# A change to a kernel

A Trainium2 kernel in raw Bass. Each change is traced through the code before it is run; then its result is given, and at the end why.

## The inputs

From the reference program:

~~~python
D_MODEL = 1024
BATCH = 1
SEQ = 256
DEPTH = 1
CHUNK = 64
HEAD_DIM = 64
N_RWKV_HEADS = 8
N_FOX_HEADS = 8
D_RWKV = N_RWKV_HEADS * HEAD_DIM
D_FOX = N_FOX_HEADS * HEAD_DIM
D_MIX = D_RWKV + D_FOX
DECAY_LORA = 64
AAA_LORA = 64
GATE_LORA = 128
R_OFF = 0
K_OFF = D_RWKV
V_OFF = 2 * D_RWKV
WD_OFF = 3 * D_RWKV
AD_OFF = WD_OFF + DECAY_LORA
GD_OFF = AD_OFF + AAA_LORA
RWKV_COLS = GD_OFF + GATE_LORA
FOX_COLS = 4 * D_FOX + N_FOX_HEADS
D_IN = RWKV_COLS + FOX_COLS
Q_BLOCK = 128
N_EXPERTS = 32
TOP_K = 4
D_EXPERT = D_MODEL
SWIGLU_ALPHA = 1.702
SWIGLU_LIMIT = 7.0
EXPERT_BLOCK = 256
NORM_EPS = 1e-6
GN_EPS = 64e-5
N_MOD = 6
kernel_name = 'hybrid_rwkv7_fox_moe_adaln_block'
_drawn_inputs = setup_inputs
def setup_inputs(seed: int = 0):
    key = jax.random.key(seed)
    ks = jax.random.split(key, 32)
    f32 = jnp.float32
    L = DEPTH
    nrm = lambda k, shape, s: jax.random.normal(k, shape, f32) * s
    gain = lambda k, shape: 1.0 + 0.05 * jax.random.normal(k, shape, f32)
    return {
        'x': nrm(ks[0], (BATCH, SEQ, D_MODEL), 1.0),
        'c': nrm(ks[1], (BATCH, D_MODEL), 1.0),
        'w_ada': nrm(ks[2], (L, D_MODEL, N_MOD * D_MODEL), D_MODEL ** -0.5),
        'b_ada': nrm(ks[3], (L, N_MOD * D_MODEL), 0.02),
        'norm1_g': gain(ks[4], (L, D_MODEL)),
        'w_in': nrm(ks[5], (L, D_MODEL, D_IN), D_MODEL ** -0.5),
        'mu_shift': jax.random.uniform(ks[6], (L, RWKV_COLS), f32),
        'w0': jax.random.uniform(ks[7], (L, D_RWKV), f32, -6.0, -1.0),
        'w2': nrm(ks[8], (L, DECAY_LORA, D_RWKV), 0.5 * DECAY_LORA ** -0.5),
        'a0': nrm(ks[9], (L, D_RWKV), 0.5),
        'a2': nrm(ks[10], (L, AAA_LORA, D_RWKV), AAA_LORA ** -0.5),
        'g2': nrm(ks[11], (L, GATE_LORA, D_RWKV), GATE_LORA ** -0.5),
        'k_k': 0.85 + nrm(ks[12], (L, D_RWKV), 0.05),
        'k_a': gain(ks[13], (L, D_RWKV)),
        'r_k': nrm(ks[14], (L, N_RWKV_HEADS, HEAD_DIM), 0.1),
        'gn_w': gain(ks[15], (L, D_RWKV)),
        'gn_b': nrm(ks[16], (L, D_RWKV), 0.02),
        'b_f': jax.random.uniform(ks[17], (L, N_FOX_HEADS), f32, 1.0, 5.0),
        'q_norm_g': gain(ks[18], (L, HEAD_DIM)),
        'k_norm_g': gain(ks[19], (L, HEAD_DIM)),
        'o_norm_g': gain(ks[20], (L, HEAD_DIM)),
        'w_out': nrm(ks[21], (L, D_MIX, D_MODEL), D_MIX ** -0.5),
        'norm2_g': gain(ks[22], (L, D_MODEL)),
        'w_router': nrm(ks[23], (L, D_MODEL, N_EXPERTS), D_MODEL ** -0.5),
        'b_router': nrm(ks[24], (L, N_EXPERTS), 0.01),
        'w_gate_up': nrm(ks[25], (L, N_EXPERTS, D_MODEL, 2 * D_EXPERT), D_MODEL ** -0.5),
        'b_gate_up': nrm(ks[26], (L, N_EXPERTS, 2 * D_EXPERT), 0.02),
        'w_down': nrm(ks[27], (L, N_EXPERTS, D_EXPERT, D_MODEL), D_EXPERT ** -0.5),
        'b_down': nrm(ks[28], (L, N_EXPERTS, D_MODEL), 0.02),
        'final_g': gain(ks[29], (D_MODEL,)),
    }
def setup_inputs(seed=0):
    import zlib
    import numpy as np
    out = dict(_drawn_inputs(seed))
    spreads = {}
    factors = {'gn_w': 2.972,
     'gn_b': 4.077,
     'q_norm_g': 4.365,
     'k_norm_g': 4.3,
     'b_router': 3.106,
     'b_gate_up': 6.822,
     'b_down': 8.0}
    for name, (base, spread) in spreads.items():
        noise = np.random.default_rng([zlib.crc32(name.encode()), seed]).standard_normal(out[name].shape)
        drawn = base * np.exp(spread * noise) if base else spread * noise
        out[name] = jnp.asarray(drawn.astype(out[name].dtype))
    for name, factor in factors.items():
        out[name] = (out[name] * factor).astype(out[name].dtype)
    return out
~~~

## The kernel

This version passes the check below. Parts that the changes do not touch are left out, as marked.

~~~python
import concourse.bass as bass
from concourse import mybir
from contextlib import ExitStack
F32 = mybir.dt.float32
F32R = mybir.dt.float32r
BF16 = mybir.dt.bfloat16
I32 = mybir.dt.int32
I8 = mybir.dt.int8
U32 = mybir.dt.uint32
ALU = mybir.AluOpType
ACT = mybir.ActivationFunctionType
AX = mybir.AxisListType
P = 128
D = 1024
KT = D // P
T = 256
TT = T // P
# ... lines 18 to 24 left out
NE = 32
TOPK = 4
CT = 4
CAP = P // CT
NQ = D // CT
MAXB = T // CAP
TABLES = 7
KSTEPS = 4
NI = NE + T * TOPK // CAP
# ... lines 34 to 40 left out
BLK = 64
# ... lines 42 to 63 left out
def build(nc, x, c, w_ada, b_ada, norm1_g, w_in, mu_shift, w0, w2, a0, a2, g2, k_k, k_a, r_k, gn_w,
# ... lines 65 to 67 left out
    with ctx:
        sems = {}
        def S(name):
            if name not in sems:
                sems[name] = ctx.enter_context(nc.semaphore(name))
            return sems[name]
        def place(name, shape, dt, offset):
            n = {I8: 1, BF16: 2}.get(dt, 4)
            for d in shape[1:]:
                n *= d
            assert offset + n <= nc.sbuf_usable_end, (name, offset + n - nc.sbuf_usable_end)
            return nc.alloc_sbuf_tensor_at(name, list(shape), dt, offset=offset), offset + (n + 31) // 32 * 32
        class Region:
            def __init__(self, offset):
                self.at = offset
            def __call__(self, name, shape, dt=F32):
                t, self.at = place(name, shape, dt, self.at)
                return t
        both = Region((nc.sbuf_base + 63) // 64 * 64)
        raw = both("raw", [P, RING, KT, NC])
        ident = both("ident", [P, P])
        items = both("items", [1, NI + 3], I32)
        n_items = both("n_items", [1, 2], I32)
        last_item = both("last_item", [1, NE], I32)
        first_item = both("first_item", [1, NE + 1], I32)
        hback = place("hback", [P, P], F32, both.at)[0]
        pos = both("pos", [P, TT, NE])
        gates = both("gates", [P, TT, NE])
        slots = both("slots", [P, CAP])
        shT = both("shT", [P, 2, CT])
        base = both.at
        SLOT = 4096
        moe = Region(base + 17 * SLOT)
        aT = moe("aT", [P, 4, 2, CAP])
        gated = moe("gated", [P, 4, 2, CAP])
        sig = gated
        ups = moe("ups", [P, 4, 2, CAP])
        evy = moe("evy", [P, NQ])
        assert moe.at <= base + 18 * SLOT
        moe = Region(base + 18 * SLOT)
        xT = moe("xT", [P, 2, CT, CAP])
# ... lines 109 to 125 stand in the diff
        scat = moe("scat", [P, T])
        onehot = moe("onehot", [P, TT, CAP])
        bias_i = moe("bias_i", [P, 4, 4])
        late = moe.at
        spare = moe("spare", [P, 1])
        ones = moe("ones", [P, P])
        order = place("order", [1, NE], I32, moe.at)[0]
        hsum = moe("hsum", [P, CAP])
        dn2 = [place(f"dn2_{u}", [P, n], F32, base + at * SLOT)[0] for u, at, n in ((0, 19, 4 * D), (2, 25, 2 * D))]
        def at_slot(n, name, shape, dt=F32, off=0):
            return place(name, shape, dt, base + n * SLOT + off)[0]
# ... lines 137 to 191 left out
        LR = place("LR", [P, NU, 4, P], F32, ring_at + 4 * KT * NC * 4)[0]
        t_at = ring_at + SRING * KT * NC * 4
        Td = place("Td", [P, NU, BLK], F32, t_at)[0]
        TdT = place("TdT", [P, NU, BLK], F32, t_at + 4096)[0]
        XT_ = place("XT_", [P, 2, GU8 * BLK], F32, t_at + 12288)[0]
        tail = Region(base + 25 * SLOT)
# ... lines 198 to 207 left out
        csw = tail("csw", [P, KT, CAP])
        selm = tail("selm", [P, 3 * CT])
# ... lines 210 to 222 left out
        assert tail.at <= late, tail.at - late
# ... lines 224 to 232 left out
        shrow = at_slot(9, "shrow", [CT, 2 * P])
# ... lines 234 to 243 left out
        rt = Region(base + 17 * SLOT)
        brt = rt("brt", [P, NE])
        logits = rt("logits", [P, TT, NE + TOPK])
        others = rt("others", [P, TT, NE + TOPK])
        top8 = rt("top8", [P, TT, 8])
        texp = rt("texp", [P, TT, NE])
        tsum = rt("tsum", [P, TT])
        shprod = rt("shprod", [P, KT, NE])
        sel = rt("sel", [P, TT, NE])
        nblk = rt("nblk", [P, NE])
        ends = rt("ends", [P, NE + 1])
        stri = rt("stri", [P, P])
# ... lines 256 to 261 stand in the diff
        shcol = rt("shcol", [P, KT])
        shw = rt("shw", [P, NE])
        rs2 = rt("rs2", [P, 2])
        assert rt.at <= base + 18 * SLOT
        x1q = at_slot(16, "x1q", [P, NC], off=2048)
        gate2 = at_slot(8, "gate2", [P, D])
        yo = at_slot(4, "yo", [P, TT, D])
# ... lines 269 to 308 left out
        def gu_src(e, v):
            return gu_view[bass.ds(e, 1), :, v:v + 1, :].rearrange("e p v n -> (e p) (v n)")
        def gu_half(e, u):
            return gu_view[bass.ds(e, 1), :, u // 2:u // 2 + 1, u % 2 * 2 * D:(u % 2 + 1) * 2 * D].rearrange("e p v n -> (e p) (v n)")
        def dn_src(e, u, n=1):
            return dn_view[bass.ds(e, 1), :, u // 2:u // 2 + 1, u % 2 * 2 * D:(u % 2 + n) * 2 * D].rearrange("e p a n -> (e p) (a n)")
# ... lines 315 to 346 left out
        def pairs(b, at=0):
            return slice(at + b, at + NC, 4)
# ... lines 349 to 356 left out
        def _(sp):
# ... lines 358 to 404 left out
            for u in (7, 4, 5, 6, 2):
                if u == 2:
                    sp.wait_ge(S("gate2_ready"), 1)
                sp.wait_ge(*free[u])
                load_gu_half(sp, 1, u, 1)
            sp.wait_ge(S("items_ready"), 2)
# ... lines 411 to 414 left out
            def expert_at(n):
                return sp.value_load(order[0:1, n], min_val=0, max_val=NE - 1)
# ... lines 417 to 421 left out
            before = sp.value_load(last_item[0:1, 0:1], min_val=0, max_val=NI)
            next_gu(2, before, 0)
            sp.wait_ge(S("items_ready"), TABLES)
            with sp.Fori(1, NE // 2 - 1) as q:
                for p in range(2):
                    n = 2 * q + p
                    before = sp.value_load(last_item[0:1, bass.ds(n - 2, 1)], min_val=0, max_val=NI)
                    next_dn(expert_at(bass.ds(n, 1)), before, p)
                    before = sp.value_load(last_item[0:1, bass.ds(n - 1, 1)], min_val=0, max_val=NI)
                    next_gu(expert_at(bass.ds(n + 1, 1)), before, 1 - p)
            before = sp.value_load(last_item[0:1, NE - 4:NE - 3], min_val=0, max_val=NI)
            next_dn(expert_at(slice(NE - 2, NE - 1)), before, 0)
            before = sp.value_load(last_item[0:1, NE - 3:NE - 2], min_val=0, max_val=NI)
# ... lines 435 to 437 left out
            before = sp.value_load(last_item[0:1, NE - 2:NE - 1], min_val=0, max_val=NI)
# ... lines 439 to 446 left out
        def _(pool):
            made = [0]
            def step(ins):
                made[0] += 1
                ins.then_inc(S("pool_step"), 1)
                pool.wait_ge(S("pool_step"), made[0])
            g = nc.gpsimd
            def keep(t, pattern, base_, mult, op=ALU.is_ge, fill=0.0):
                step(g.affine_select(out=t, in_=t, compare_op=op, fill=fill, base=base_,
                                     pattern=pattern, channel_multiplier=mult))
            step(g.memset(ident[:, :], 0.0))
            keep(ident[:, :], [[-1, P]], 0, 1, ALU.not_equal, 1.0)
            step(g.memset(csw[:, :, :], 0.0))
            step(g.memset(selm[:, :], 0.0))
            g.memset(ones[:, :], 1.0).then_inc(S("consts"), 1)
# ... lines 462 to 468 left out
            keep(causal[:, :], [[-1, P]], 0, 1, ALU.is_ge, -1e30)
            for half in range(2):
                rows = slice(half * HD, half * HD + HD)
                step(g.tensor_copy(hsum[:, half:half + 1], blk[:, half * HD:half * HD + 1]))
                step(g.tensor_copy(identd[rows, :], ident[rows, rows]))
            step(g.memset(hsum[:, 2:CAP], 0.0))
            step(g.tensor_scalar(center[:, :], blk[:, :], -1.0 / HD, None, ALU.mult))
            g.tensor_tensor(center[:, :], center[:, :], ident[:, :], ALU.add).then_inc(S("consts"), 1)
# ... lines 477 to 489 left out
            g.iota(slots[:, :], pattern=[[1, CAP]], base=1, channel_multiplier=0,
                   allow_small_or_imprecise_dtypes=True).then_inc(S("consts"), 1)
# ... lines 492 to 494 left out
            for t in (Td, TdT):
                g.tensor_copy(t[:, :, :], identd[:, :].unsqueeze(1).to_broadcast([P, NU, BLK])).then_inc(S("T_ident"), 1)
# ... lines 497 to 501 left out
            for part in range(4):
                hs = slice(2 * part, 2 * part + 2)
                mask = causal[:, :].unsqueeze(1).to_broadcast([P, 2, P])
# ... lines 505 to 515 left out
            g.memset(zero[:, :], 0.0).then_inc(S("consts"), 1)
# ... lines 517 to 524 left out
            for n, t in enumerate((gate1, scale2)):
                row = (0, 2)[n]
                pool.dma_start(t[:, :], mod_d[row * D:(row + 1) * D].partition_broadcast(P))\
# ... lines 528 to 535 left out
            for q in range(CT):
                half = q // 2
                pool.dma_start(bdn[q * NE:(q + 1) * NE, :], b_down[0][:, half * NC:(half + 1) * NC]).then_inc(S("late2_in"), 16)
            for q in range(CT):
                pool.dma_start(bgu[q * NE:(q + 1) * NE, :], b_gate_up[0][:, q * NC:(q + 1) * NC]).then_inc(S("late2_in"), 16)
            pool.dma_start(gate2[:, :], mod_d[3 * D:4 * D].partition_broadcast(P)).then_inc(S("late2_in"), 16)
            step(g.memset(stri[:, :], 1.0))
            keep(stri[:, :], [[1, P]], -1, -1)
            for q in range(CT):
                rows = slice(q * CAP, (q + 1) * CAP)
                step(g.iota(item_of[rows, :], pattern=[[CAP, 3]], base=-1, channel_multiplier=1,
                            allow_small_or_imprecise_dtypes=True))
                step(g.iota(seat_of[rows, :], pattern=[[0, 1]], base=-4, channel_multiplier=1,
# ... lines 549 to 555 stand in the diff
                for t in range(TT):
                    ins = g.tensor_tensor(gatehot[:, t, :, :], onehot[:, t, :].unsqueeze(1).to_broadcast([P, CT, CAP]),
# ... lines 558 to 567 stand in the diff
        def _(act_e):
            a = nc.scalar
            nrows = 0
            for name, src in (('c', c[0]), ('norm1_g', norm1_g[0]), ('mu_shift', mu_shift[0]), ('w0', w0[0]),
                              ('a0', a0[0]), ('k_k', k_k[0]), ('k_a', k_a[0]), ('gn_w', gn_w[0]),
                              ('gn_b', gn_b[0]), ('b_ada', b_ada[0, 0:2 * D])):
                n = src.shape[0] // P
                act_e.dma_start(rowv[ROW[name]:ROW[name] + n, :], src.rearrange("(r n) -> r n", n=P))\
# ... lines 576 to 781 left out
            a.activation(spare[:, :], ident[:, 0:1], ACT.Exp)
# ... lines 783 to 787 left out
            for half in range(2):
                pair = slice(2 * half, 2 * half + 2)
                i = a.activation(biasT[:, :, :, pair], bT[:, :, :, pair], ACT.Identity, bias=float(half))
            i.then_inc(S("biasT_ready"), 1)
# ... lines 792 to 794 left out
            def take_gu(i):
                act_e.wait_ge(S("gu_mm"), 8 * i + 8)
                act_e.wait_ge(S("turned"), i + 1)
# ... lines 798 to 806 left out
            def sigmoid(i):
                act_e.wait_ge(S("gate_ready"), i + 1)
                a.activation(sig[:, :, :, :], gated[:, :, :, :], ACT.Silu, scale=ALPHA).then_inc(S("sig_ready"), 1)
# ... lines 810 to 814 left out
            def last_slab(e, after):
                act_e.wait_ge(S("items_ready"), TABLES)
                following = act_e.value_load(order[0:1, e], min_val=0, max_val=NE - 1)
                act_e.wait_ge(S("dn_mm"), 4 * after)
                load_dn(act_e, following, 3, 0)
            act_e.wait_ge(S("moe_free"), 1)
            take_xg(0)
            act_e.wait_ge(S("gT_mm"), 1)
            a.activation(gT[:, :], bank[6][:, 0:T], ACT.Copy).then_inc(S("gT_ready"), 1)
            act_e.wait_ge(S("late2_in"), 16 * 10)
            for j in range(CT):
                rows = slice(j * CAP, (j + 1) * CAP)
                i = a.activation(gate2q[rows, :], gate2[rows, j * NQ:(j + 1) * NQ], ACT.Copy, scale=1.0 / ALPHA)
# ... lines 828 to 834 stand in the diff
                for p in range(2):
                    first, e = after, 2 * q + p
                    after = act_e.value_load(first_item[0:1, bass.ds(e + 1, 1)], min_val=1, max_val=NI)
                    with act_e.Fori(first, after) as i:
                        item(i)
                    last_slab(bass.ds(e + 1, 1), after)
            after = act_e.value_load(first_item[0:1, NE - 2:NE - 1], min_val=1, max_val=NI)
            for p in range(2):
                first = after
                after = act_e.value_load(first_item[0:1, NE - 1 + p:NE + p], min_val=1, max_val=NI)
# ... lines 845 to 848 left out
            a.activation(spare[:, :], ident[:, 0:1], ACT.Sqrt)
# ... lines 850 to 864 left out
        def _(dve):
            v = nc.vector
            made = [0]
            def step(ins):
                made[0] += 1
                ins.then_inc(S("dve_step"), 1)
                dve.wait_ge(S("dve_step"), made[0])
            def ts(out_, in_, s1, s2, op0, op1=None):
                return v.tensor_scalar(out_, in_, s1, s2, op0, op1) if op1 is not None \
                    else v.tensor_scalar(out_, in_, s1, None, op0)
            def stt(out_, in0, s, in1, op0, op1):
                return v.scalar_tensor_tensor(out=out_, in0=in0, scalar=s, in1=in1, op0=op0, op1=op1)
# ... lines 877 to 881 left out
            step(ts(colof('q_norm_g'), colof('q_norm_g'), HD ** -0.5, None, ALU.mult))
            dve.wait_ge(S("ss_ready"), TT)
            ts(ss[:, :], ss[:, :], 1.0 / D, NORM_EPS, ALU.mult, ALU.add).then_inc(S("ms_ready"), 1)
            dve.wait_ge(S("rms_ready"), 1)
            step(v.reciprocal(rs[:, :], rs[:, :]))
            for t in range(TT):
                ts(x_sb[:, t, :], x_sb[:, t, :], rs[:, t:t + 1], None, ALU.mult).then_inc(S("xn_ready"), 1)
            dve.wait_ge(S("csig"), 1)
            dve.wait_ge(S("consts"), 2)
            tt(csw[:, :, 0], csil[:, :], colof('c', 0, 8), ALU.mult).then_inc(S("csw_ready"), 1)
            v.tensor_reduce(sumsel[:, :], ident[:, :].rearrange("p (q c) -> p c q", q=CT)[:, 0:NROWS, :], AX.X,
                            ALU.add).then_inc(S("csw_ready"), 1)
            v.tensor_copy(selm[:, CT:2 * CT], ident[:, 0:P:CAP]).then_inc(S("csw_ready"), 1)
            dve.wait_ge(S("csw_ready"), 2)
            v.tensor_copy(hback[:, :].rearrange("p (h c) -> p h c", h=2),
                          sumsel[:, 0:2].unsqueeze(2).to_broadcast([P, 2, HD])).then_inc(S("hback_ready"), 1)
# ... lines 898 to 900 left out
            step(stt(modc[:, 8:16], modc[:, 8:16], 1.0, colof('norm1_g', 0, 8), ALU.add, ALU.mult))
            v.memset(ss[:, :], 0.0).then_inc(S("modc_ready"), 1)
            for k in range(4, KT):
                dve.wait_ge(S("xnT"), k // 2 + 1)
                ts(hT[:, k, :], bank[k // 2][:, (k % 2) * T:(k % 2) * T + T], modc[:, 8 + k:9 + k], modc[:, k:k + 1], ALU.mult, ALU.add)\
                    .then_inc(S("hT_rest"), 1)
            def shift(n, j):
# ... lines 908 to 913 left out
                for t, m in enumerate(tiles):
                    i = stt(dst[:, t, :], dtmp[:, t, :], colof('mu_shift', m), pz[:, m, 1:T + 1],
# ... lines 916 to 918 left out
            def inverse(t, cols, k):
                dve.wait_ge(S("hrms"), k)
                step(v.reciprocal(t[:, 0:cols], t[:, 0:cols]))
                v.memset(spare[:, :], 0.0).then_inc(S("inv_ready"), 1)
            def pairs_of(b):
                return bank[b][:, :].rearrange("p (m t) -> p m t", m=2)
            dve.wait_ge(S("consts"), 3)
            shift(0, 3)
            dve.wait_ge(S("lora_ev"), 2)
            step(ts(logd[:, :, :], logd[:, :, :], -EXPM05, None, ALU.mult))
# ... lines 929 to 936 left out
            tt(d1c, cumc, cumc[:, :, HD - 1:HD].to_broadcast([P, NF * TT, P]), ALU.subtract)\
# ... lines 938 to 943 left out
            tt(dtmp[:, :, P:T], cum[:, :, 0:P], cum[:, :, P - 1:P].to_broadcast([P, NF, P]), ALU.subtract)\
# ... lines 945 to 948 left out
            for m in range(NF):
                i = ts(kk_f[:, m, :], k_f[:, m, :], colof('k_k', m), None, ALU.mult)
# ... lines 951 to 953 left out
            for m in range(NF):
                i = ts(dtmp[:, m, :], a_f[:, m, :], -1.0, colof('k_a', m), ALU.add, ALU.mult)
            step(i)
            step(stt(k_f[:, :, :], dtmp[:, :, :], 1.0, k_f[:, :, :], ALU.add, ALU.mult))
            dve.wait_ge(S("sums_mm"), 1)
            ts(kinv[:, :], bank[2][:, 0:T], 1e-24, None, ALU.max).then_inc(S("hms"), 1)
            shift(2, 0)
            inverse(kinv, T, 1)
            for m in range(NF):
                i = stt(dtmp[:, m, :], r_f[:, m, :], colof('r_k', m), k_f[:, m, :], ALU.mult, ALU.mult)
# ... lines 964 to 976 left out
            stt(nBr[:, :, :, :].rearrange("p m c t -> p (m c t)"), b_f_[:, :, :].rearrange("p m t -> p (m t)"), -1.0,
# ... lines 978 to 986 left out
            stt(nBb[:, :, :], b_f_[:, :, 0:P], -1.0, logd[:, :, P:T], ALU.mult, ALU.mult)\
                .then_inc(S("tm_src"), 1)
            def take_lr(us):
                for u in us:
                    dve.wait_ge(S("lr_mm"), u + 1)
                    b = bank[4 + u % 4][:, :].rearrange("p (a b t) -> p a (b t)", a=2, b=2)
                    v.copy_predicated(LR[:, u, :, :].rearrange("p (a b) t -> p a (b t)", a=2),
                                      lrmask[:, :, :].rearrange("p b t -> p (b t)").unsqueeze(1)
                                      .to_broadcast([P, 2, 2 * P]), b).then_inc(S("lr_ev"), 1)
# ... lines 996 to 1004 left out
            for g in range(2):
                dve.wait_ge(S("nL_T"), g + 1)
                us = slice(8 * g, 8 * g + 8)
                v.copy_predicated(Td[:, us, :], levd[:, 0:1, :].to_broadcast([P, GU8, BLK]),
                                  bank[6 + g][:, :].rearrange("p (u t) -> p u t", u=GU8))
                for half in range(2):
                    rows, other = halves(half)
                    i = v.copy_predicated(TdT[other, us, :], levdT[other, 0:1, :].to_broadcast([HD, GU8, BLK]),
# ... lines 1013 to 1015 left out
            ts(qkinv[:, :], bank[5][:, :], 1.0 / HD, NORM_EPS, ALU.mult, ALU.add).then_inc(S("hms"), 1)
            inverse(qkinv, 2 * T, 2)
            def update(s):
# ... lines 1019 to 1021 left out
                if s < STEPS - 2:
                    v.copy_predicated(Td[:, us, :], levd[:, n:n + 1, :].to_broadcast([P, GU8, BLK]),
                                      bank[6][:, :].rearrange("p (u t) -> p u t", u=GU8))
                    v.copy_predicated(TdT[:, us, :], levdT[:, n:n + 1, :].to_broadcast([P, GU8, BLK]),
# ... lines 1026 to 1029 left out
            def norm_qk(n, name):
                w = pf[:, 4 * n:4 * n + 4, :]
                dve.wait_ge(S("sums_mm"), 9 + 2 * n)
                for t in range(2):
                    i = stt(w[:, t::2, :], w[:, t::2, :], colof(name), pairs_of(2 + t), ALU.mult, ALU.mult)
# ... lines 1035 to 1041 left out
            step(ts(ncum[:, :], fz[:, :], -1.0, None, ALU.mult))
# ... lines 1043 to 1045 left out
            step(stt(fz[:, :], fz[:, :], 0.0, ncum[:, :], ALU.min, ALU.subtract))
            v.tensor_tensor_scan(ncum[:, :], ones[0:NH, 0:1].to_broadcast([NH, T]), fz[:, :], 0.0,
# ... lines 1048 to 1050 left out
            for m in range(NF):
                i = stt(bonus[:, m, :], bonus[:, m, :], colof('gn_b', m), g_f[:, m, :], ALU.add, ALU.mult)
            step(i)
            def weigh(h):
                dve.wait_ge(S("s_mm"), h + 1)
                if h >= 2:
                    dve.wait_ge(S("pr_T"), h - 1)
                p_h = pr[:, h % 2, :]
                b = bank[h % 2]
                dve.wait_ge(S("tiles_ready"), h // 2 + 1)
                tt(p_h[:, 0:P], b[:, 0:P], cumm[:, h, :], ALU.add)
                tt(p_h[:, P:3 * P], b[:, P:3 * P], cumb[:, h, :], ALU.add).then_inc(S("s_ev"), 1)
                dve.wait_ge(S("s_ev"), h + 1)
                v.tensor_reduce(rmax[:, h % 2, 0:1], p_h[:, 0:P], AX.X, ALU.max)
                step(v.tensor_reduce(rmax[:, h % 2, 1:2], p_h[:, P:3 * P], AX.X, ALU.max))
                ts(rmax[:, h % 2, :], rmax[:, h % 2, :], -1.0, None, ALU.mult).then_inc(S("smax"), 1)
            def normalize(h):
# ... lines 1068 to 1070 left out
                ts(p_h[:, 0:P], p_h[:, 0:P], rinv[:, h % 2, 0:1], None, ALU.mult)
                ts(p_h[:, P:3 * P], p_h[:, P:3 * P], rinv[:, h % 2, 1:2], None, ALU.mult)\
                    .then_inc(S("pr_ready"), 1)
            for h in range(4):
                if h:
                    normalize(h - 1)
                weigh(h)
# ... lines 1078 to 1085 left out
            weigh(4)
            update(11)
            dve.wait_ge(S("ogate"), 1)
            step(ts(pf[:, 12:16, :], pf[:, 12:16, :], colof('o_norm_g'), None, ALU.mult))
            normalize(4)
            weigh(5)
# ... lines 1092 to 1095 left out
            weigh(6)
            dve.wait_ge(S("sums_mm"), 13)
            for m in range(NF):
                dve.wait_ge(S("ysq_ready"), m // 2 + 1)
                i = stt(yT[:, m, :], bank[(7, 4)[m // 2]][:, (m % 2) * T:(m % 2) * T + T], colof('gn_w', m), g_f[:, m, :],
# ... lines 1101 to 1104 left out
            ts(yinv[:, :], bank[6][:, 0:T], 1.0 / HD, GN_EPS, ALU.mult, ALU.add).then_inc(S("hms"), 1)
            inverse(yinv, T, 3)
            weigh(7)
# ... lines 1108 to 1119 left out
            ts(oinv[:, :], bank[0][:, 0:T], 1.0 / HD, NORM_EPS, ALU.mult, ALU.add).then_inc(S("hms"), 1)
# ... lines 1121 to 1130 left out
                dve.wait_ge(S("wo_mm"), n + 1)
                step(tt(xtmp[:, :], bank[WO_BANK[n]][:, :], gate1[:, cols], ALU.mult))
                tt(x1[:, t, cols], xtmp[:, :], x1[:, t, cols], ALU.add).then_inc(S("x1_ready"), 1)
                dve.wait_ge(S("x1_ready"), n + 1)
                tt(h2[t][:, cols], x1[:, t, cols], scale2[:, cols], ALU.mult).then_inc(S("h2p_ready"), 1)
                if n < 2:
                    dve.wait_ge(S("opened"), 2)
                    v.tensor_copy(bank[SUM_BANK[n]][:, :], x1[:, t, cols]).then_inc(S("x1_moved"), 1)
# ... lines 1139 to 1144 stand in the diff
            v.tensor_reduce(shw[:, :], shprod[:, :, :].rearrange("p k e -> p e k"), AX.X, ALU.add).then_inc(S("shw_ready"), 1)
            add_mix(1)
            add_mix(2)
            dve.wait_ge(S("ss_ready"), TT + 2)
            step(ts(ss2[:, 0:1], ss2[:, 0:1], 1.0 / D, NORM_EPS, ALU.mult, ALU.add))
            stt(ss2[:, 0:1], ss2[:, 1:2], 1.0 / D, ss2[:, 0:1], ALU.mult, ALU.add).then_inc(S("ms_ready"), 1)
            dve.wait_ge(S("late2_in"), 16 * 10)
            for half in range(2):
# ... lines 1153 to 1165 left out
            step(ts(ss2[:, 2:3], ss2[:, 2:3], 1.0 / D, NORM_EPS, ALU.mult, ALU.add))
            stt(ss2[:, 2:3], ss2[:, 3:4], 1.0 / D, ss2[:, 2:3], ALU.mult, ALU.add).then_inc(S("ms_ready"), 1)
# ... lines 1168 to 1171 left out
            for t in range(TT):
                i = stt(logits[:, t, 0:NE], bank[3][:, t * NE:(t + 1) * NE], rs2[:, t:t + 1], shw[:, :], ALU.mult, ALU.add)
# ... lines 1174 to 1181 left out
            tt(sel[:, :, :], others[:, :, 0:NE], logits[:, :, 0:NE], ALU.not_equal).then_inc(S("sel_ready"), 1)
            tt(texp[:, :, :], logits[:, :, 0:NE], top8[:, :, 0:1].to_broadcast([P, TT, NE]), ALU.subtract)\
                .then_inc(S("tdiff"), 1)
            v.memset(bias_i[:, :, :], 0.0).then_inc(S("moe_free"), 1)
            ranks = bank[2][:, 0:TT * NE].rearrange("p (t e) -> p t e", t=TT)
            dve.wait_ge(S("sel_ready"), 1)
            dve.wait_ge(S("rank_mm"), 1)
            step(stt(pos[:, :, 0:1], ranks[:, :, 0:1], 1.0, sel[:, :, 0:1], ALU.add, ALU.mult))
            for t in range(TT):
                i = ts(onehot[:, t, :], slots[:, :], pos[:, t, 0:1], None, ALU.is_equal)
            i.then_inc(S("onehot_ready"), 1)
            dve.wait_ge(S("texp_ready"), 1)
            step(tt(texp[:, :, :], texp[:, :, :], sel[:, :, :], ALU.mult))
            step(v.tensor_reduce(tsum[:, :], texp[:, :, :], AX.X, ALU.add))
            step(v.reciprocal(tsum[:, :], tsum[:, :]))
            tt(gates[:, :, :], texp[:, :, :], tsum[:, :].unsqueeze(2).to_broadcast([P, TT, NE]), ALU.mult)\
                .then_inc(S("sel_ready"), 1)
            dve.wait_ge(S("rank_mm"), 2)
            step(ts(nblk[:, :], bank[5][:, 2 * NE:3 * NE], 1.0, 15.25, ALU.max, ALU.add))
            step(ts(nblk[:, :], nblk[:, :], 1.0 / CAP, ROUND, ALU.mult, ALU.add))
            step(ts(nblk[:, :], nblk[:, :], -ROUND, None, ALU.add))
# ... lines 1203 to 1208 stand in the diff
            def take_xT(i):
                dve.wait_ge(S("xT_mm"), i + 1)
                tt(xT[:, :, :, :].rearrange("p b q c -> p (b q) c"),
                   bank[3][:, 0:T].rearrange("p (b q c) -> p (b q) c", b=2, q=CT),
# ... lines 1213 to 1254 stand in the diff
                    self.i, self.at = i, {}
                def step(self, name, ins):
                    self.at[name] = len(self.at) + 1
                    ins.then_inc(S("item_step"), 1)
                def wait(self, name):
                    dve.wait_ge(S("item_step"), self.i * K + self.at[name])
            def select(i):
                e_i = dve.value_load(items[0:1, bass.ds(i + 1, 1)], min_val=0, max_val=NE - 1)
                for t in range(TT):
                    ins = ts(onehot[:, t, :], slots[:, :], pos[:, t, bass.ds(e_i, 1)], None, ALU.is_equal)
                ins.then_inc(S("onehot_ready"), 1)
            def pick_tokens(i, body):
                body.step("slots", ts(slots[:, :], slots[:, :], float(CAP), None, ALU.add))
                body.wait("slots")
                dve.wait_ge(S("xg_mm"), i + 1)
                dve.wait_ge(S("gatehot_ready"), i + 1)
                select(i + 1)
            def pick_bias(i, body):
# ... lines 1273 to 1278 stand in the diff
                body.wait("bias")
                body.step("gate", tt(gated[:, :, :, :], turned[:, :, 0:2, :],
                                     bias_i[:, :, 0:2].unsqueeze(3).to_broadcast([P, 4, 2, CAP]), ALU.add))
                body.wait("gate")
                ts(gated[:, :, :, :], gated[:, :, :, :], LIMIT, None, ALU.min).then_inc(S("gate_ready"), 1)
                tt(ups[:, :, :, :], turned[:, :, 2:4, :],
                   bias_i[:, :, 2:4].unsqueeze(3).to_broadcast([P, 4, 2, CAP]), ALU.add).then_inc(S("tr_ev"), 1)
            def act(i, body):
                dve.wait_ge(S("tr_ev"), i + 2)
                body.step("clip", ts(ups[:, :, :, :], ups[:, :, :, :], 1.0 - LIMIT, 1.0 + LIMIT, ALU.max, ALU.min))
                dve.wait_ge(S("sig_ready"), i + 1)
                body.wait("clip")
                if not isinstance(i, int):
                    dve.wait_ge(S("dn_mm"), 4 * i)
                tt(aT[:, :, :, :], sig[:, :, :, :], ups[:, :, :, :], ALU.mult).then_inc(S("aT_ready"), 1)
            def take_y(i):
                dve.wait_ge(S("dn_mm"), 4 * i + 4)
# ... lines 1296 to 1305 stand in the diff
                take_xT(i + 1)
                assert len(body.at) == K
            n_it = dve.value_load(n_items[0:1, 0:1], min_val=0, max_val=NI - NE) + NE
            item(0)
            with dve.Fori(1, n_it) as i:
                item(i)
            take_y(n_it - 1)
            dve.wait_ge(S("end_in"), 16)
            dve.wait_ge(S("scattered"), n_it + 1)
            def mean(t):
                dve.wait_ge(S("ss_ready"), TT + 4 + 2 * t + 2)
                step(ts(ss3[:, 2 * t:2 * t + 1], ss3[:, 2 * t:2 * t + 1], 1.0 / D, NORM_EPS, ALU.mult, ALU.add))
                stt(ss3[:, 2 * t:2 * t + 1], ss3[:, 2 * t + 1:2 * t + 2], 1.0 / D, ss3[:, 2 * t:2 * t + 1], ALU.mult, ALU.add)\
# ... lines 1319 to 1322 left out
            def finish(n):
                t, cols = n // 2, slice(n % 2 * NC, (n % 2 + 1) * NC)
                dve.wait_ge(S("ss_ready"), TT + 5 + n)
                stt(yo[:, t, cols], bank[SUM_BANK[n]][:, :], rs3[:, t:t + 1], fg[:, cols], ALU.mult, ALU.mult)\
# ... lines 1327 to 1336 left out
        def _(pe):
            mm, tr = nc.tensor.matmul, nc.tensor.transpose
            pe.wait_ge(S("consts"), 1)
            pe.wait_ge(S("rows_in"), 16 * NROWDMA)
            tr(bank[5][:, 0:NROW], rowv[:, :], ident[0:NROW, 0:NROW]).then_inc(S("rowsT"), 1)
            def ada_rows(k, rows, b):
                for q in range(CT):
                    i = mm(bank[b][q * CAP:(q + 1) * CAP, :], csw[:, k, :], rows[:, q * NC:(q + 1) * NC],
                           start=k == 0, stop=k == KT - 1)
                i.then_inc(S("ada_used"), 1)
            def turn_x(pair):
                for k in (2 * pair, 2 * pair + 1):
                    for t in range(TT):
                        pe.wait_ge(S("xn_ready"), t + 1)
                        i = tr(bank[k // 2][:, (k % 2) * T + t * P:(k % 2) * T + (t + 1) * P],
                               x_sb[:, t, k * P:(k + 1) * P], ident[:, :])
# ... lines 1353 to 1360 left out
            for s in range(4):
                i = mm(bank[6][:, 4 * s:4 * s + 4], first4[:, s * P:(s + 1) * P], ident[:, 0:P:CAP], start=True, stop=True)
# ... lines 1363 to 1378 left out
            def head_sums(src, b, at=0):
                for m in range(NF):
                    i = mm(bank[b][m * CAP:(m + 1) * CAP, at:at + T], hsum[:, :], src[:, m, :], start=True, stop=True)
                i.then_inc(S("sums_mm"), 1)
            sent = [0]
            def back_heads(src, at, banks, before):
                for half in range(2):
                    for t in range(2):
                        m = 2 * half + t
                        rows = slice(m * CAP, (m + 1) * CAP)
                        i = mm(bank[banks[t]][:, half * T:half * T + T], hback[rows, :], src[rows, at:at + T],
# ... lines 1390 to 1419 left out
            pe.wait_ge(S("consts"), 3)
# ... lines 1421 to 1453 left out
            def turn_tm(n):
# ... lines 1455 to 1458 left out
                for m in range(NF):
                    i = tr(bank[b][:, m * P:(m + 1) * P], src[:, m, :], ident[:, :])
# ... lines 1461 to 1483 left out
            for g in range(2):
                for n in range(GU8):
                    for half in range(2):
                        rows = slice(half * HD, half * HD + HD)
                        i = mm(bank[6 + g][rows, n * BLK:(n + 1) * BLK], LR[rows, GU8 * g + n, 0, rows], ident[rows, rows],
# ... lines 1489 to 1510 left out
            def level_t(s):
# ... lines 1512 to 1514 left out
                for n in range(GU8):
                    u = GU8 * g + n
                    at = slice(n * BLK, (n + 1) * BLK)
                    if whole:
                        for half in range(2):
                            rows, other = halves(half)
                            mm(bank[6][rows, at], TdT[other, u, :], XT_[other, s % 2, at], start=True, stop=True)
                        for half in range(2):
                            other = halves(half)[1]
                            i = mm(bank[7][other, at], XT_[other, s % 2, at], TdT[other, u, :], start=True, stop=True)
                    else:
                        i = mm(bank[7][0:HD, at], XT_[0:HD, s % 2, at], TdT[0:HD, u, :], start=True, stop=True)
# ... lines 1527 to 1567 left out
            def turn_probs(h):
# ... lines 1569 to 1571 left out
                for b in range(3):
                    i = tr(bank[5][:, b * P:(b + 1) * P], pr[:, h % 2, b * P:(b + 1) * P], ident[:, :])
# ... lines 1574 to 1655 left out
            mm(bank[0][0:NROWS, :], selm[:, CT:3 * CT], mid4[:, :], start=True, stop=False)
            mm(bank[0][0:NROWS, :], selm[:, 0:2 * CT], last8[:, :], start=False, stop=False)
            mm(bank[0][0:NROWS, :], ident[0:NROWS, 0:NROWS], brows[:, :], start=False, stop=True).then_inc(S("mod_mm"), 1)
# ... lines 1659 to 1675 left out
            pe.wait_ge(S("consts"), 4)
# ... lines 1677 to 1690 left out
            def turn_h2(t, n):
                pe.wait_ge(S("h2p_ready"), 2 * t + n + 1)
                for k in range(4):
                    i = tr(bank[(0, 1, 6, 2)[2 * t + n]][:, k * P:(k + 1) * P],
                           h2[t][:, pairs(k, n * NC)], ident[:, :])
# ... lines 1696 to 1711 left out
            for b in range(2):
                tr(bank[5][:, 3 * NE + b * CT:3 * NE + (b + 1) * CT], shrow[:, b:2 * P:2], ident[0:CT, 0:CT])
# ... lines 1714 to 1721 left out
            for b in range(4):
                i = tr(bank[6][:, b * P:(b + 1) * P], bgu[:, pairs(b)], ident[:, :])
            i.then_inc(S("bias_T"), 1)
            open_sums((2, 3))
            pe.wait_ge(S("sel_ready"), 1)
            pe.wait_ge(S("consts"), 5)
            mm(bank[2][:, 0:NE], stri[:, :], sel[:, 0, :], start=True, stop=True)
            mm(bank[2][:, NE:2 * NE], ones[:, :], sel[:, 0, :], start=True, stop=False)
            mm(bank[2][:, NE:2 * NE], stri[:, :], sel[:, 1, :], start=False, stop=True)\
                .then_inc(S("rank_mm"), 1)
            mm(bank[5][:, 2 * NE:3 * NE], ones[:, :], sel[:, 0, :], start=True, stop=False)
            mm(bank[5][:, 2 * NE:3 * NE], ones[:, :], sel[:, 1, :], start=False, stop=True).then_inc(S("rank_mm"), 1)
# ... lines 1734 to 1765 left out
            def down(i, p, q):
                pe.wait_ge(S("aT_ready"), i + 1)
                pe.wait_ge(S("y_ev"), i + 1)
                for u in range(4):
                    if u != 1:
                        pe.wait_ge(*dn_landed(u, p, q))
                    for k in (2 * u, 2 * u + 1):
                        for j in range(CT):
                            at = (k % 2) * D + j * NQ
# ... lines 1775 to 1777 left out
            def turn(i):
# ... lines 1779 to 1782 left out
                g.then_inc(S("turned"), 1)
# ... lines 1784 to 1797 left out
            pe.wait_ge(S("moe_free"), 1)
            pe.wait_ge(S("h2_ready"), TT)
            gather(0)
            pe.wait_ge(S("sel_ready"), 2)
            pe.wait_ge(S("biasT_ready"), 1)
# ... lines 1803 to 1808 left out
            pe.wait_ge(S("items_ready"), 1)
# ... lines 1810 to 1833 left out
            pe.wait_ge(S("items_ready"), TABLES)
# ... lines 1835 to 1861 left out
~~~

## The check

Each version is built for the chip and then run in the instruction-level simulator with its race detector on. The run must end, and the outputs must be finite and agree with the reference within bounds. A version can fail by a data race, a semaphore race, a deadlock, NaN or inf, wrong values, a read of memory that it has not written, or a refusal by the build. The simulator fills memory that was never written with NaN and refuses most reads of bytes that still belong to an earlier tile. The race detector takes semaphore waits and drains, with what follows from them, as order. Queue order serves between TensorE's matmuls and transposes, except in the row-tile case below; on another engine it does not order a compute instruction's write after an earlier compute instruction's read, whatever the distance. It also counts as data races, when nothing orders them, two engines on one PSUM bank and 32-partition quadrant, reads included; two matmuls from different row tiles of one tiling mode into one bank and quadrant; and two Pool instructions in which different Q7 cores both read or both write the same 16 partitions, the cores being counted from each operand's start partition. A wait on an engine's compute instruction covers its earlier compute instructions. Most reads of SBUF or PSUM bytes last written under another tensor's name are refused, padding included.

## Change 1, to the kernel above

~~~diff
--- before.py
+++ after.py
@@ -109,17 +109,17 @@
         xg = moe("xg", [P, NQ])
         gatehot = moe("gatehot", [P, TT, CT, CAP])
         gate2q = moe("gate2q", [P, NQ])
-        sort = Region(base + 18 * SLOT + 2048)
+        sort = Region(base + 17 * SLOT)
         key = sort("key", [P, NE])
         rank = sort("rank", [P, NE])
         seat = sort("seat", [P, NE])
+        picked = sort("picked", [P, NE])
         spans = sort("spans", [P, 2, NE])
         hits = sort("hits", [P, 3, NE])
-        sort = Region(base + 17 * SLOT)
-        versus = place("versus", [P, NE, NE], BF16, sort.at)[0]
         until = sort("until", [P, 3, NE])
         column = sort("column", [P, 3, NE])
-        row = sort("row", [P, 3, NE])
+        turned_row = place("turned_row", [P, 3, NE], F32, sort.at - 2 * 384)[0]
+        by_expert = sort("by_expert", [P, 4])
         assert moe.at <= base + 19 * SLOT
         evg = place("evg", [P, NC], F32, base + 16 * SLOT + SLOT // 2)[0]
         moe = Region(base + 27 * SLOT)
@@ -256,6 +256,8 @@
         item_of = rt("item_of", [P, 3])
         seat_of = rt("seat_of", [P, 1])
         found = rt("found", [P, 5])
+        same = rt("same", [P, NE])
+        fixed = rt("fixed", [P, 2])
         biasT = at_slot(16, "biasT", [P, NE, 4, 4])
         xtmp = at_slot(15, "xtmp", [P, NC])
         ss2 = rt("ss2", [P, 4])
@@ -549,7 +551,9 @@
                             allow_small_or_imprecise_dtypes=True))
             g.memset(found[:, :], 0.0).then_inc(S("consts"), 1)
             def weigh(i):
-                e_i = pool.value_load(items[0:1, bass.ds(i + 1, 1)], min_val=0, max_val=NE - 1)
+                e_i = 0
+                if not isinstance(i, int):
+                    e_i = pool.value_load(items[0:1, bass.ds(i + 1, 1)], min_val=0, max_val=NE - 1)
                 pool.wait_ge(S("onehot_ready"), i + 1)
                 if not isinstance(i, int):
                     pool.wait_ge(S("st_mm"), i)
@@ -558,10 +562,11 @@
                                           gates[:, t, bass.ds(e_i, 1)].unsqueeze(2).to_broadcast([P, CT, CAP]),
                                           ALU.mult)
                 ins.then_inc(S("gatehot_ready"), 1)
+            pool.wait_ge(S("moe_free"), 1)
+            pool.wait_ge(S("sel_ready"), 2)
+            weigh(0)
             pool.wait_ge(S("items_ready"), TABLES)
             n_it = pool.value_load(n_items[0:1, 0:1], min_val=0, max_val=NI - NE) + NE
-            pool.wait_ge(S("moe_free"), 1)
-            weigh(0)
             with pool.Fori(1, n_it) as i:
                 weigh(i)
         @block.scalar
@@ -828,7 +833,7 @@
             i.then_inc(S("gate2_ready"), 1)
             act_e.wait_ge(S("init_mm"), 1)
             act_e.wait_ge(S("items_ready"), 1)
-            act_e.wait_ge(S("items_ready"), TABLES)
+            act_e.wait_ge(S("moe_free"), 1)
             a.activation(sig[:, 0, 0, 0:1], ident[:, 0:1], ACT.Silu)
             with act_e.Fori(0, NE // 2 - 1) as q:
                 after = act_e.value_load(first_item[0:1, bass.ds(2 * q, 1)], min_val=0, max_val=NI)
@@ -1139,6 +1144,11 @@
             for t in range(TT):
                 v.memset(logits[:, t, NE:], NONE)
             v.memset(ends[:, 0:1], 0.0)
+            dve.wait_ge(S("consts"), 5)
+            step(v.tensor_reduce(same[:, :], ident[:, :].rearrange("p (q c) -> p c q", q=CT), AX.X, ALU.add))
+            step(ts(fixed[:, 0:1], seat_of[:, 0:1], -1.5, None, ALU.is_ge))
+            step(stt(fixed[:, 1:2], fixed[:, 0:1], -1.0, seat_of[:, 0:1], ALU.add, ALU.mult))
+            step(ts(fixed[:, 1:2], fixed[:, 1:2], -1.0, None, ALU.mult))
             add_mix(0)
             dve.wait_ge(S("shift_in"), 16 * 3)
             step(tt(shprod[:, :, :], wr[:, :, :], shcol[:, :].unsqueeze(2).to_broadcast([P, KT, NE]), ALU.mult))
@@ -1203,6 +1213,8 @@
             step(v.tensor_tensor_scan(ends[:, 1:4], ones[:, 0:3], nblk[:, 0:3], 0.0, ALU.mult, ALU.add))
             v.tensor_copy(first_item[:, 0:4], ends[0:1, 0:4]).then_inc(S("items_ready"), 1)
             ts(last_item[:, 0:3], ends[0:1, 1:4], -1.0, None, ALU.add).then_inc(S("items_ready"), 1)
+            v.memset(items[0:1, 1:2], 0)
+            step(ts(items[0:1, 2:3], ends[0:1, 1:2], 1.5, None, ALU.is_lt))
             v.tensor_copy(spans[:, 0, :], slots[:, :])
             step(stt(key[:, :], nblk[:, :], float(NE), slots[:, :], ALU.mult, ALU.add))
             step(ts(key[:, 0:3], slots[:, 0:3], -1.0, -float(NE * NE), ALU.mult, ALU.add))
@@ -1213,42 +1225,6 @@
                    shT[:, :, :].rearrange("p b q -> p (b q)").unsqueeze(2).to_broadcast([P, 2 * CT, CAP]), ALU.add)\
                     .then_inc(S("xT_ready"), 1)
             take_xT(0)
-            step(tt(versus[:, :, :], key[:, :].unsqueeze(1).to_broadcast([P, NE, NE]),
-                    key[:, :].unsqueeze(2).to_broadcast([P, NE, NE]), ALU.is_gt))
-            step(v.tensor_reduce(rank[:, :], versus[:, :, :], AX.X, ALU.add))
-            step(ts(seat[:, :], rank[:, :], 13.5, -29.0, ALU.is_ge, ALU.mult))
-            step(stt(seat[:, :], rank[:, :], 2.0, seat[:, :], ALU.mult, ALU.add))
-            step(ts(seat[:, 0:3], slots[:, 0:3], -5.0, None, ALU.add))
-            step(tt(versus[:, :, :], seat[:, :].unsqueeze(1).to_broadcast([P, NE, NE]),
-                    seat[:, :].unsqueeze(2).to_broadcast([P, NE, NE]), ALU.is_lt))
-            step(tt(versus[:, :, :], versus[:, :, :], nblk[:, :].unsqueeze(1).to_broadcast([P, NE, NE]), ALU.mult))
-            step(v.tensor_reduce(rank[:, :], versus[:, :, :], AX.X, ALU.add))
-            tt(spans[:, 1, :], rank[:, :], nblk[:, :], ALU.add)
-            step(stt(pos[:, :, :], rank[:, :].unsqueeze(1).to_broadcast([P, TT, NE]), float(CAP), ranks, ALU.mult, ALU.add))
-            tt(hits[:, :, :], item_of[:, :].unsqueeze(2).to_broadcast([P, 3, NE]),
-               rank[:, :].unsqueeze(1).to_broadcast([P, 3, NE]), ALU.is_ge)
-            step(tt(until[:, :, :], item_of[:, :].unsqueeze(2).to_broadcast([P, 3, NE]),
-                    spans[:, 1:2, :].to_broadcast([P, 3, NE]), ALU.is_lt))
-            step(tt(hits[:, :, :], hits[:, :, :], until[:, :, :], ALU.mult))
-            tt(until[:, :, :], hits[:, :, :], slots[:, :].unsqueeze(1).to_broadcast([P, 3, NE]), ALU.mult)
-            step(stt(pos[:, :, :], pos[:, :, :], 1.0, sel[:, :, :], ALU.add, ALU.mult))
-            step(v.tensor_reduce(found[:, 0:3], until[:, :, :], AX.X, ALU.add))
-            step(ts(column[:, :, :], found[:, 0:3].unsqueeze(2).to_broadcast([P, 3, NE]), -1.0, 0.0, ALU.add, ALU.max))
-            step(v.transpose(row[:, :, :].rearrange("p c e -> p (c e)"), column[:, :, :].rearrange("p c e -> p (c e)")))
-            v.tensor_copy(items[:, :], row[0:1, :, :].rearrange("p c e -> p (c e)")[:, 0:NI + 3]).then_inc(S("items_ready"), 1)
-            step(ts(key[:, :], seat[:, :], seat_of[:, 0:1], None, ALU.is_equal))
-            step(tt(hits[:, 0:2, :], spans[:, :, :], key[:, :].unsqueeze(1).to_broadcast([P, 2, NE]), ALU.mult))
-            step(v.tensor_reduce(found[:, 3:5], hits[:, 0:2, :], AX.X, ALU.add))
-            step(ts(column[:, 0:2, :], found[:, 3:5].unsqueeze(2).to_broadcast([P, 2, NE]), -1.0, None, ALU.add))
-            step(v.transpose(until[:, 0:2, :].rearrange("p c e -> p (c e)"), column[:, 0:2, :].rearrange("p c e -> p (c e)")))
-            v.tensor_copy(order[:, :], until[0:1, 0, :]).then_inc(S("items_ready"), 1)
-            v.tensor_copy(last_item[:, 3:NE], until[0:1, 1, 3:NE]).then_inc(S("items_ready"), 1)
-            ts(n_items[:, :], until[0:1, 1, NE - 1:NE].to_broadcast([1, 2]), float(1 - NE), None, ALU.add).then_inc(S("items_ready"), 1)
-            ts(first_item[:, 4:NE + 1], until[0:1, 1, 3:NE], 1.0, None, ALU.add).then_inc(S("items_ready"), 1)
-            v.memset(evy[:, :], 0.0).then_inc(S("turned"), 1)
-            dve.wait_ge(S("items_ready"), TABLES)
-            dve.wait_ge(S("biasT_ready"), 1)
-            dve.wait_ge(S("gate2_ready"), 1)
             K = KSTEPS
             class Body:
                 def __init__(self, i):
@@ -1273,6 +1249,51 @@
                 e = dve.value_load(items[0:1, bass.ds(i + 1, 1)], min_val=0, max_val=NE - 1)
                 body.step("bias", v.tensor_copy(bias_i[:, :, :].rearrange("p b j -> p (b j)"),
                                                 biasT[:, bass.ds(e, 1), :, :].rearrange("p e b j -> p (e b j)")))
+            def own(n, row):
+                step(tt(picked[:, :], row, same[:, :], ALU.mult))
+                step(v.tensor_reduce(by_expert[:, n:n + 1], picked[:, :], AX.X, ALU.add))
+            def over_experts(row, n):
+                step(v.tensor_copy(picked[:, :], by_expert[:, n:n + 1].to_broadcast([P, NE])))
+                step(v.transpose(row, picked[:, :]))
+            own(0, key[:, :])
+            step(ts(picked[:, :], key[:, :], by_expert[:, 0:1], None, ALU.is_gt))
+            step(v.tensor_reduce(by_expert[:, 1:2], picked[:, :], AX.X, ALU.add))
+            step(ts(by_expert[:, 2:3], by_expert[:, 1:2], 13.5, -29.0, ALU.is_ge, ALU.mult))
+            step(stt(by_expert[:, 2:3], by_expert[:, 1:2], 2.0, by_expert[:, 2:3], ALU.mult, ALU.add))
+            step(stt(by_expert[:, 2:3], by_expert[:, 2:3], fixed[:, 0:1], fixed[:, 1:2], ALU.mult, ALU.add))
+            over_experts(seat[:, :], 2)
+            step(stt(picked[:, :], seat[:, :], by_expert[:, 2:3], nblk[:, :], ALU.is_lt, ALU.mult))
+            step(v.tensor_reduce(by_expert[:, 3:4], picked[:, :], AX.X, ALU.add))
+            over_experts(rank[:, :], 3)
+            tt(spans[:, 1, :], rank[:, :], nblk[:, :], ALU.add)
+            step(stt(pos[:, :, :], rank[:, :].unsqueeze(1).to_broadcast([P, TT, NE]), float(CAP), ranks, ALU.mult, ALU.add))
+            tt(hits[:, :, :], item_of[:, :].unsqueeze(2).to_broadcast([P, 3, NE]),
+               rank[:, :].unsqueeze(1).to_broadcast([P, 3, NE]), ALU.is_ge)
+            step(tt(until[:, :, :], item_of[:, :].unsqueeze(2).to_broadcast([P, 3, NE]),
+                    spans[:, 1:2, :].to_broadcast([P, 3, NE]), ALU.is_lt))
+            step(stt(pos[:, :, :], pos[:, :, :], 1.0, sel[:, :, :], ALU.add, ALU.mult))
+            dve.wait_ge(S("biasT_ready"), 1)
+            opening = Body(0)
+            pick_tokens(0, opening)
+            pick_bias(0, opening)
+            step(tt(hits[:, :, :], hits[:, :, :], until[:, :, :], ALU.mult))
+            step(tt(until[:, :, :], hits[:, :, :], spans[:, 0:1, :].to_broadcast([P, 3, NE]), ALU.mult))
+            step(v.tensor_reduce(found[:, 0:3], until[:, :, :], AX.X, ALU.add))
+            step(ts(column[:, :, :], found[:, 0:3].unsqueeze(2).to_broadcast([P, 3, NE]), -1.0, 0.0, ALU.add, ALU.max))
+            step(v.transpose(turned_row[:, :, :].rearrange("p c e -> p (c e)"), column[:, :, :].rearrange("p c e -> p (c e)")))
+            v.tensor_copy(items[:, 3:], turned_row[0:1, :, :].rearrange("p c e -> p (c e)")[:, 3:NI + 3]).then_inc(S("items_ready"), 1)
+            step(ts(key[:, :], seat[:, :], seat_of[:, 0:1], None, ALU.is_equal))
+            step(tt(hits[:, 0:2, :], spans[:, :, :], key[:, :].unsqueeze(1).to_broadcast([P, 2, NE]), ALU.mult))
+            step(v.tensor_reduce(found[:, 3:5], hits[:, 0:2, :], AX.X, ALU.add))
+            step(ts(column[:, 0:2, :], found[:, 3:5].unsqueeze(2).to_broadcast([P, 2, NE]), -1.0, None, ALU.add))
+            step(v.transpose(until[:, 0:2, :].rearrange("p c e -> p (c e)"), column[:, 0:2, :].rearrange("p c e -> p (c e)")))
+            v.tensor_copy(order[:, :], until[0:1, 0, :]).then_inc(S("items_ready"), 1)
+            v.tensor_copy(last_item[:, 3:NE], until[0:1, 1, 3:NE]).then_inc(S("items_ready"), 1)
+            ts(n_items[:, :], until[0:1, 1, NE - 1:NE].to_broadcast([1, 2]), float(1 - NE), None, ALU.add).then_inc(S("items_ready"), 1)
+            ts(first_item[:, 4:NE + 1], until[0:1, 1, 3:NE], 1.0, None, ALU.add).then_inc(S("items_ready"), 1)
+            v.memset(evy[:, :], 0.0).then_inc(S("turned"), 1)
+            dve.wait_ge(S("items_ready"), TABLES)
+            dve.wait_ge(S("gate2_ready"), 1)
             turned = bank[2][:, :].rearrange("p (b j c) -> p b j c", b=4, j=4)
             def join(i, body):
                 dve.wait_ge(S("turned"), i + 2)
@@ -1296,10 +1317,10 @@
                 dve.wait_ge(S("scattered"), i + 1)
                 tt(evy[:, :], bank[6][:, 0:NQ], gate2q[:, :], ALU.mult).then_inc(S("y_ev"), 1)
             def item(i):
-                body = Body(i)
-                pick_tokens(i, body)
-                pick_bias(i, body)
+                body = opening if isinstance(i, int) else Body(i)
                 if not isinstance(i, int):
+                    pick_tokens(i, body)
+                    pick_bias(i, body)
                     take_y(i - 1)
                 join(i, body)
                 act(i, body)
~~~

### Trace

1. The hunks, in order.
- SBUF layout: `sort` moves to `base + 17 * SLOT`. `picked` and `by_expert` are added, `versus` and `row` go, and `turned_row` is placed at `sort.at - 2 * 384`.
- `rt`: `same` and `fixed` are added after `found`.
- Pool: `weigh(0)` uses `e_i = 0` and runs before the wait on `items_ready` TABLES, after `moe_free` 1 and `sel_ready` 2.
- ACT: the wait on `items_ready` TABLES before the one-column Silu into `sig` becomes a wait on `moe_free` 1.
- DVE early: a wait on `consts` 5, then `same` and `fixed` are computed.
- DVE after `last_item`: `items[0:1, 1:2]` and `items[0:1, 2:3]` are written early.
- DVE sort: the 32x32 comparison is replaced by per-partition comparison through `own` and `over_experts`. `pick_tokens(0)` and `pick_bias(0)` are hoisted into it, and `item(0)` reuses `opening`.

2. Layout of slot 17, in bytes from `base + 17*SLOT`. `sort`: key 0-128, rank 128-256, seat 256-384, picked 384-512, spans 512-768, hits 768-1152, until 1152-1536, column 1536-1920. `sort.at` is then 1920, so `turned_row` is at 1152-1536, exactly `until`; by_expert is at 1920-1936. `moe`: aT 0-1024, gated (and `sig`) 1024-2048, ups 2048-3072, evy 3072-4096. `rt`: brt 0, logits 128, others 416, top8 704, texp 768-1024, tsum 1024-1056, shprod 1056-2080, sel 2080-2336, nblk 2336-2464, ends 2464-2624, stri 2624-3136, item_of 3136, seat_of 3168, found 3200, same 3232-3360, fixed 3360-3392, ss2, shcol, shw, rs2 up to 3616. The assertion on 4096 holds.

3. Does the alias of `turned_row` and `until` break a read? `found[:, 0:3]` is reduced from `until` under `step`, then `column` is built under `step`, then the transpose writes `turned_row`. The copy to `items[:, 3:]` reads it. `until[:, 0:2]` is rewritten four steps later, and each `step` wait covers that copy. Later reads take `until[0:1, 0, :]` and `until[0:1, 1, ...]`, written as `until`. Closed.

4. Do the sort buffers trample live `rt` data? The sort ends at 1936, below sel at 2080 and nblk at 2336, which it still reads. logits, others, top8, texp and tsum are dead once `gates` is written; later DVE steps cover them on DVE. ACT's texp result was awaited by `texp_ready`. shprod was reduced long before. Closed on the printed accesses.

5. Is the per-expert arithmetic sound? `same` sums `ident` over q, giving 1 where p mod 32 equals c, so `own` leaves key[p mod 32] on each partition. Rank counts `key > own`, as `versus` did. `seat_of` is -4 + p within a block of 32: -4, -3, -2, -1, and so on. `fixed[0]` is 0 for p = 0, 1, 2 and 1 from p = 3. `fixed[1]` is (f-1)*seat_of*-1, which is seat_of for p < 3: -4, -3, -2. The old code gave `slots - 5` = -4, -3, -2. It matches. `over_experts` broadcasts the column and transposes in 32x32 blocks, which the Trainium skill states is what the Vector transpose does; each block holds experts 0..31, so every row becomes the expert vector. Closed.

6. The hoisted first body: K = 4 steps. `opening` takes slots as 1 and bias as 2; join adds gate as 3; act adds clip as 4. `len(body.at) == K` holds. `pick_tokens(0)` adds 32 to `slots`, so has every use of the old `slots` finished? `spans[:, 0, :]` was copied before, and `found` now multiplies by `spans[:, 0:1, :]`. Key used `slots` earlier. Closed.

7. `select(1)` reads `items[0:1, 2:3]`, which is 1 when ends[1] < 1.5, that is, when expert 0 has one block, otherwise 0. `pick_bias(0)` reads `items[0:1, 1:2]` = 0. Both are covered by the `step` on the second write. `pos` is finished under `step` before `select(1)`, and `gatehot_ready` 1 comes from Pool's `weigh(0)`.

8. Could Pool's early `weigh(0)` deadlock or race? It needs `onehot_ready` 1, `moe_free` 1 and `sel_ready` 2, all raised by DVE before the sort. gatehot is in slot 18, which the sort has now left. `gates` is complete at `sel_ready` 2. Closed. DVE's `consts` 5 comes from Pool's `found` memset; no printed Pool wait before it needs later DVE work, though parts of Pool's program are left out.

9. ACT's early Silu: `act_e.wait_ge(S("moe_free"), 1)`, then `a.activation(sig[:, 0, 0, 0:1], ident[:, 0:1], ACT.Silu)`. `sig = gated`, so it writes bytes 1024-1028 on all 128 partitions. Which DVE tensor holds these bytes? tsum earlier, and in the sort `hits`: (1024 - 768) / 4 = 64, which is `hits[:, 2, 0]`.

10. Is the tsum use ordered before it? ACT also waits `items_ready` 1, raised by the `first_item` copy after the tsum steps. That side closes.

11. Is the `hits` use ordered? DVE writes `hits[:, :, :]` with `item_of >= rank`, multiplies it by `until`, and reads it into `until`, all after `items_ready` 1 and 2. ACT may start at `items_ready` 1, so it has no wait placing the Silu after these. `init_mm` is the other wait; its producer on PE is left out, but ACT already waited for it next to `items_ready` 1 and nothing printed makes it follow the sort. The removed TABLES = 7 wait was the one that put the Silu after the final use of slot 17.

12. Does DVE order the Silu before its writes instead? The Silu carries no increment. DVE's waits before and around `hits` are `xT_mm` 1 (PE), `biasT_ready` 1 and later `gate2_ready` 1, both raised by ACT before the Silu, and `xg_mm` 1 and `gatehot_ready` 1, which PE's `gather(0)` and Pool serve. ACT's later work on item 0 needs `turned` 1 from the evy memset and `gate_ready` 1 from `join(0)`, both after the sort. No edge comes back from the Silu before `hits` is written. Two engines write the same four bytes unordered.

13. Weighing: the arithmetic, the aliasing in `until` and the hoisted steps hold. The unordered pair is ACT's write of `sig[:, 0, 0, 0:1]` against DVE's write and reads of `hits[:, 2, 0]`. It exists on every schedule for a detector that goes by waits; a wrong value in the third item column would be only a possible consequence. The forecast is a data race in SBUF.

Verdict before the run: it fails with a data race (chance of passing: 7 in 100).

### Result

The version failed with a data race.

~~~text
RaceCondition: Single-core race (core 0)
WRITE(hits_73) without proper synchronization with prior op WRITE(gated_61) which is Activation instruction #172, but this WRITE is only synchronized with Activation instructions through #166.
Prior Instruction I-1293 : ACT Activation wait:S[moe_free]>=1 out=[dt.float32@gated_61_set:[[256, 128], [1, 1]]] in=[dt.float32@ident_50_set:[[128, 128], [1, 1]], 0, 1, 0] func=ActivationFunctionType.Silu 
Current Instruction I-2101 : DVE TensorTensor wait:S[dve_step]>=82 out=[dt.float32@hits_73_set:[[96, 128], [1, 96]]] in=[dt.float32@item_of_202_set:[[3, 128], [1, 3], [0, 32]], dt.float32@rank_69_set:[[32, 128], [0, 3], [1, 32]]] op=AluOpType.is_ge 
~~~

## Trying a fix

Steps 9 to 12 found this fault: I-1293 is the Silu into `sig`, named `gated_61`, and I-2101 is the `is_ge` write of `hits_73`. The scratch result needs bytes outside slot 17; `spare`, already a dummy target, supplies them without delaying ACT until TABLES.

~~~diff
--- before.py
+++ after.py
@@ -835,5 +835,5 @@
             act_e.wait_ge(S("items_ready"), 1)
             act_e.wait_ge(S("moe_free"), 1)
-            a.activation(sig[:, 0, 0, 0:1], ident[:, 0:1], ACT.Silu)
+            a.activation(spare[:, :], ident[:, 0:1], ACT.Silu)
             with act_e.Fori(0, NE // 2 - 1) as q:
                 after = act_e.value_load(first_item[0:1, bass.ds(2 * q, 1)], min_val=0, max_val=NI)
~~~

`spare` lies past slot 27, outside `sort`, and no printed line reads it. DVE's printed memsets of it precede `moe_free`, for which ACT waits; ACT's own Exp write is covered by its wait for `items_ready` 1, which DVE raises after its wait for `texp_ready`, and the Sqrt write comes after the item loop's waits. The early wait and the hoisted body stay. No space or count changes. The remaining risk is a second fault behind the first, in the hoisted body or in left-out readers of `items` and slot 17; the printed accesses look ordered, so passing is likely. Chance of passing: 85 in 100.

The patched version passed the check.

The run confirms that moving the Silu's result out of `hits` ends the race; it was not run on a chip. The patch cures the fault for the check, adds no order and gives up nothing: the early wait and the hoisted body stay. One phrase of the forecast is false: "`spare` lies past slot 27". `spare` starts 1344 bytes into the region at `base + 27 * SLOT`, inside slot 27.

## Why change 1 failed

The checker needs order, from waits or drains, between two engines' accesses to the same SBUF bytes when at least one of them writes; the Trainium skill's architecture page also calls unsynced access a hazard. Before the change, the TABLES wait protected these bytes, then part of `versus` and later of `row`.

By arithmetic (not run) a chip's results survive. The Silu output is unused, and it is nonzero only on partition 0. Before the multiply it meets `until` = 0, since expert 0 ends by item 8 and column 2 starts at 63. After it, it adds about 0.731 for item 63; `-1.0`, then max 0.0, gives 0, and at most 63 items (0 to 62) exist.

On a chip. Only the checker objects to this; by the code and the pages no harm to the result on a chip follows (not run).

The trace in hindsight. The trace's forecast was right. Steps 9, 11 and 12 decided it: the alias at byte 1024, the lost TABLES wait, and no edge back from ACT.

Two phrases are false. Step 11's "after the final use of slot 17" should name the sort's last use of `hits`; `evy`, `gated`, `ups` and `aT` use the slot later. Step 13's "a wrong value in the third item column" cannot follow, because the sum is clamped to 0 and item 63 never exists.

Steps 8, 11 and 12 rest partly on left-out lines, such as the producers of `init_mm` and `xg_mm`. The message closes the doubt in steps 11 and 12: it reports DVE synchronized with Activation only through #166. The patched version keeps the `turned_row` alias, the early `weigh(0)` and the hoisted body, so the doubt in step 8 closes too.

To carry over. When a scratch region is moved onto other tensors or a wait is weakened, check even a dummy activation whose output nothing reads: list the bytes its output covers and find the order that separates them from every other engine's use of those bytes.
